# A change to a kernel

A Trainium2 kernel in raw Bass. Each change is traced through the code before it is run; then its result is given, and at the end why.

## The inputs

From the reference program:

~~~python
D_MODEL = 2048
BATCH = 1
SEQ = 512
DEPTH = 1
DEC_BATCH = 8
DEC_SEQ = 4
PAST_LEN = 4096
PAGE_SIZE = 128
D_MIX = D_MODEL
D_GLA = D_MIX // 2
GLA_HEADS = 4
GLA_DK = D_GLA // 2 // GLA_HEADS
GLA_DV = D_GLA // GLA_HEADS
GLA_RANK = 16
GLA_TAU = 16.0
GLA_CHUNK = 64
D_CONV = D_MIX // 4
CONV_W = 3
D_CM = D_MIX // 4
CM_HEADS = 4
CM_HD = D_CM // CM_HEADS
CM_CHUNK = 128
D_FF = ((8 * D_MODEL + 3 * 256 - 1) // (3 * 256)) * 256
EPS = 1e-6
IN_SIZES = (GLA_HEADS * GLA_DK, GLA_HEADS * GLA_DK, D_GLA, D_GLA, GLA_RANK,
            D_CONV, D_CONV, D_CONV, D_CM, D_CM)
D_IN = sum(IN_SIZES)
kernel_name = "hybrid_gla_shortconv_chunkmlp_step"
_drawn_inputs = setup_inputs
def setup_inputs(seed: int = 0) -> dict:
    key = jax.random.key(seed)
    ks = jax.random.split(key, 24)
    nrm = lambda k, s: jax.random.normal(k, s, dtype=jnp.float32)
    return {
        "x_prompt": nrm(ks[0], (BATCH, SEQ, D_MODEL)),
        "x_sample": nrm(ks[1], (DEC_BATCH, DEC_SEQ, D_MODEL)),
        "state_gla": nrm(ks[2], (DEPTH, DEC_BATCH, GLA_HEADS, GLA_DK, GLA_DV)),
        "state_conv": nrm(ks[3], (DEPTH, DEC_BATCH, CONV_W - 1, D_CONV)),
        "norm1_g": 1.0 + 0.05 * nrm(ks[4], (DEPTH, D_MODEL)),
        "w_in": nrm(ks[5], (DEPTH, D_MODEL, D_IN)) * D_MODEL ** -0.5,
        "w_a2": nrm(ks[6], (DEPTH, GLA_RANK, GLA_HEADS * GLA_DK)) * GLA_RANK ** -0.5,
        "b_a": 0.1 * nrm(ks[7], (DEPTH, GLA_HEADS * GLA_DK)),
        "gla_g": 1.0 + 0.05 * nrm(ks[8], (DEPTH, D_GLA)),
        "conv_w": nrm(ks[9], (DEPTH, CONV_W, D_CONV)) * CONV_W ** -0.5,
        "conv_b": 0.01 * nrm(ks[10], (DEPTH, D_CONV)),
        "cm_ln_g": 1.0 + 0.05 * nrm(ks[11], (DEPTH, D_CM)),
        "cm_ln_b": 0.01 * nrm(ks[12], (DEPTH, D_CM)),
        "cm_ws": 0.1 * nrm(ks[13], (DEPTH, CM_HEADS, CM_CHUNK, CM_CHUNK)),
        "cm_bs": 1.0 + 0.1 * nrm(ks[14], (DEPTH, CM_HEADS, CM_CHUNK)),
        "w_out": nrm(ks[15], (DEPTH, D_MIX, D_MODEL)) * D_MIX ** -0.5,
        "norm2_g": 1.0 + 0.05 * nrm(ks[16], (DEPTH, D_MODEL)),
        "w_gate": nrm(ks[17], (DEPTH, D_MODEL, D_FF)) * D_MODEL ** -0.5,
        "w_up": nrm(ks[18], (DEPTH, D_MODEL, D_FF)) * D_MODEL ** -0.5,
        "w_down": nrm(ks[19], (DEPTH, D_FF, D_MODEL)) * D_FF ** -0.5,
        "final_g": 1.0 + 0.05 * nrm(ks[20], (D_MODEL,)),
    }
def setup_inputs(seed=0):
    import zlib
    import numpy as np
    out = dict(_drawn_inputs(seed))
    spreads = {}
    factors = {'gla_g': 3.239, 'conv_b': 8.0, 'cm_ln_b': 5.759, 'cm_bs': 3.194, 'norm2_g': 2.826}
    for name, (base, spread) in spreads.items():
        noise = np.random.default_rng([zlib.crc32(name.encode()), seed]).standard_normal(out[name].shape)
        drawn = base * np.exp(spread * noise) if base else spread * noise
        out[name] = __import__('jax').numpy.asarray(drawn.astype(out[name].dtype))
    for name, factor in factors.items():
        out[name] = (out[name] * factor).astype(out[name].dtype)
    return out
~~~

## The kernel

This version passes the check below. Parts that the changes do not touch are left out, as marked.

~~~python
from contextlib import ExitStack
import concourse.bass as bass
from concourse import mybir
F32 = mybir.dt.float32
F32R = mybir.dt.float32r
I32 = mybir.dt.int32
ALU = mybir.AluOpType
ACT = mybir.ActivationFunctionType
P = 128
D = 2048
KT = D // P
TP = 512
DB, DS = 8, 4
TS = DB * DS
T = TP + TS
QB = P + DS
TH = T // 2
HEADS, DK, DV, RANK = 4, 128, 256, 16
CHUNK = 64
# ... lines 20 to 24 left out
T_Q, T_K, T_CV, T_CU, T_V, T_CONV, T_R, N_IN = 1, 5, 9, 13, 17, 25, 37, 45
HK = KT // 2
CH = HK * P
# ... lines 28 to 39 stand in the diff
C11, C22, C12, C21 = range(4)
PARTS = ((0, 0), (1, 1), (0, 1), (1, 0))
T_OF = (0, 3, 1, 2)
T_LAST = HK - 1
MIX_ORDER = list(range(HK, KT)) + list(range(HK))
# ... lines 45 to 55 left out
BLOCKS = tuple((a * TH + at, skip, w) for a in range(2)
# ... lines 57 to 61 left out
A_KINDS = ("var1", "z", "b", "mu", "var_cm", "vvt", "p", "s", "on")
V_KINDS = A_KINDS + ("kdt", "zc", "vt", "qs")
def mixer_plan():
# ... lines 65 to 70 left out
    order = [piece for c in sorted(plan) for piece in plan[c]]
    return plan, order
class Count:
    def __init__(self):
        self.n = 0
# ... lines 76 to 82 stand in the diff
            return ctx.enter_context(nc.sbuf_tensor(name, shape, dt))
        def sem(name):
            return ctx.enter_context(nc.semaphore(name))
# ... lines 86 to 93 left out
        w_hi = sb("w_hi", [P, RING, CH], F32R)
        w_lo = sb("w_lo", [P, RING, CH], F32R)
# ... lines 96 to 102 left out
        with ExitStack() as late:
            sg_hi = late.enter_context(nc.sbuf_tensor("sg_hi", [P, 3, HK, TH], F32R))
            sg_lo = late.enter_context(nc.sbuf_tensor("sg_lo", [P, 3, HK, TH], F32R))
            hst = late.enter_context(nc.sbuf_tensor("hst", [P, 4, T], F32))
            w_22 = late.enter_context(nc.sbuf_tensor("w_22", [P, CH], F32))
            w_12 = late.enter_context(nc.sbuf_tensor("w_12", [P, CH], F32))
            w_s = late.enter_context(nc.sbuf_tensor("w_s", [P, CH], F32))
        with ExitStack() as states:
# ... lines 111 to 116 stand in the diff
        vs4 = sb("vs4", [P, HEADS * DV], F32R)
        kd4 = sb("kd4", [P, HEADS * DK], F32R)
        S = sb("S", [P, HEADS, DV])
        with nc.sbuf_tensor("alw", [P, KT, P], F32R) as alw:
# ... lines 121 to 139 left out
        mxf = mix[:].rearrange("p k t -> p (k t)")
# ... lines 141 to 155 left out
        acc = [ctx.enter_context(nc.psum_tensor(f"acc{i}", [P, 2, 512], F32)) for i in range(2)]
        g01 = ctx.enter_context(nc.psum_tensor("g01", [P, 2, 512], F32))
        g23 = ctx.enter_context(nc.psum_tensor("g23", [P, 2, 512], F32))
        g = [g01[:, 0, :], g01[:, 1, :], g23[:, 0, :], g23[:, 1, :]]
        w_11, w_21 = w_raw[:, 0, :], w_raw[:, 1, :]
        pa, pb, pc, pd = acc[1], acc[0], g01, g23
        opf_hi, opf_lo = (o[:].rearrange("p k t -> p (k t)").rearrange("p (f k t) -> p f k t", f=4, k=HK)
                          for o in (op_hi, op_lo))
        xg = trf.rearrange("p (i b t) -> p i b t", i=HK, b=4)
        hid = tmp[:].rearrange("p a t -> p (a t)").rearrange("p (b t) -> p b t", b=4)
# ... lines 166 to 169 left out
        w_t = hsf[:, 4 * TH:4 * TH + CH]
# ... lines 171 to 176 stand in the diff
            return acc[t % 2][:, :, 0:TH]
# ... lines 178 to 183 left out
        w_landed = [sem(f"w_landed{i}") for i in range(RAW)]
        hi_ready = sem("hi_ready")
        lo_ready = sem("lo_ready")
# ... lines 187 to 189 left out
        op_h = sem("op_h")
        op_rdy = sem("op_rdy")
        sq_done = sem("sq_done")
        sq_add = sem("sq_add")
        chunk_done = sem("chunk_done")
        acc_free = sem("acc_free")
        inter = sem("inter")
        post_v = sem("post_v")
# ... lines 198 to 210 left out
        mix_done = sem("mix_done")
        s0_split_h = sem("s0_split_h")
        s0_split = sem("s0_split")
# ... lines 214 to 219 stand in the diff
        std_done = sem("std_done")
        rstd_ok = sem("rstd_ok")
        h_out = sem("h_out")
        h_in = [sem(f"h_in{i}") for i in range(BATCHES)]
# ... lines 224 to 228 left out
        t_rdy = sem("t_rdy")
# ... lines 230 to 256 left out
        stored = sem("stored")
        plan, order = mixer_plan()
        def number(piece):
            return order.index(piece) + 1
# ... lines 261 to 271 stand in the diff
            return PAIRS_H[(s - FT) // BATCHES]
        def block_of(s, idx):
            return (w_11, w_s[:], w_s[:], w_12[:], w_11 if s <= FT else w_t, w_s[:], w_22[:])[idx]
# ... lines 275 to 278 left out
        def _(sp):
            def load(slot, src, c, cols=CH):
                if not isinstance(c, int) or c >= 4:
                    sp.wait_ge(hi_ready, c - 3)
                    sp.wait_ge(lo_ready, c - 3)
                sp.dma_start(w_raw[:, slot % RAW, 0:cols], src).then_inc(w_landed[slot % RAW], 16)
# ... lines 285 to 292 left out
            for i in range(2, 8):
                load_x(i)
                if i in (3, 5):
                    load(4 + i // 4, w_in[2 + i // 4], 4 + i // 4)
            for dst, src in ((idn[:], ident), (triu[:], tri), (mA[:], maskA), (mS[2 * TS:], maskS), (bm[:], bmask),
# ... lines 298 to 303 stand in the diff
                sp.wait_ge(post_v, parts(V_KINDS, ("s", i + 2)))
                sp.dma_start(s0_dram(gla_s, i), S0[:, i % 2, :]).then_inc(s0_out[i % 2], 16)
            def load_s0(i, again=0):
                if again and i >= 2:
                    sp.wait_ge(s0_out[i % 2], 16 * (i // 2))
# ... lines 309 to 314 left out
            for c in range(6, C_OUT):
# ... lines 316 to 325 left out
                if c == S_AT[-1] + 8:
                    sp.wait_ge(post_v, parts(V_KINDS, ("p", PAIRS - 1)))
                    sp.dma_start(gla_p.rearrange("h d e -> d h e"), S[:]).then_inc(stored, 16)
                    sp.wait_ge(inter, number(("s", 9)))
# ... lines 330 to 335 stand in the diff
                elif pairs_of(s) == 4:
                    src = w_d4[4 * (s - FT - 2 * BATCHES) + j]
                else:
                    src = w_d3[4 * (s - FT) + j]
                if s == 0:
                    if j < 2:
                        sp.wait_ge(hi_ready, C_ST - 3 + j)
                        sp.wait_ge(lo_ready, C_ST - 3 + j)
# ... lines 344 to 347 left out
                else:
                    sp.wait_ge(lo_ready, split(NP * (s - 1) + 4 + j))
                sp.dma_start((w_11, w_21, w_22[:], w_12[:])[j][:, 0:columns(s)], src).then_inc(blk_in[j], 16)
            def spill_h(i):
                sp.wait_ge(acc_free, N_IN + 2 * i + 2)
                sp.dma_start(h_dram[:, 2 * i:2 * i + 2, :], hst[:, 2 * (i % 2):2 * (i % 2) + 2, :]).then_inc(h_out, 16)
            def spill_hidden(j):
                sp.wait_ge(hf_rdy, j + 1)
                for d, t in zip(hf_dram, (hf_hi, hf_lo)):
                    sp.dma_start(d.rearrange("f p j t -> p f j t")[:, :, j, :], t[:].bitcast(F32)).then_inc(hf_out, 16)
            def load_form(c, p):
                j, h, e = PAIR_AT[c], PAIRS_H[c], 4 * (c % 2)
                for d, t in zip(hf_dram, (form_hi, form_lo)):
                    sp.dma_start(t[p][:, e:e + h, :].bitcast(F32), d[HID_FORM[p], :, j:j + h, :])\
# ... lines 362 to 377 stand in the diff
            sp.wait_ge(mix_done, 8)
            sp.dma_start(conv_o, cst[:]).then_inc(stored, 16)
            for s in range(1, FT):
# ... lines 381 to 387 stand in the diff
                if s % 2 == 0 and s >= 4:
# ... lines 389 to 391 left out
            sp.wait_ge(hf_out, 32 * PAIRS_H[0])
# ... lines 393 to 458 left out
        def _(act):
            own, took = Count(), Count()
            def chain(ins):
                ins.then_inc(a_own, 1)
                act.wait_ge(a_own, own.up())
# ... lines 464 to 467 left out
            def split_hi(c, slot):
                act.wait_ge(w_landed[slot % RAW], landed(c, slot))
                if not isinstance(c, int) or c >= 6:
                    act.wait_ge(chunk_done, c - 3)
                nc.scalar.copy(w_hi[:, slot % RING, :], w_raw[:, slot % RAW, :]).then_inc(hi_ready, 1)
# ... lines 473 to 560 left out
            def evac(t):
                if T_CV <= t < T_V:
                    j = t - T_CV
                    take()
                    m = mix[:, 12 + j if t < T_CU else 4 + j, :]
                    nc.scalar.activation(m, m, ACT.Gelu).then_inc(gelu_done, 1)
# ... lines 567 to 581 stand in the diff
                if c % 2 and c > 5:
                    evac(c // 2)
# ... lines 584 to 586 left out
                if c == OSQ_AT:
                    act.wait_ge(post_v, parts(V_KINDS, ("s", 9)))
                    act.wait_ge(post_v, parts(V_KINDS, ("p", PAIRS - 1)))
                    out_squares(0)
# ... lines 591 to 599 stand in the diff
                nc.scalar.activation(tmp[:, n % 2, :], src, ACT.Square).then_inc(hsq_done, 1)
# ... lines 601 to 608 stand in the diff
                nc.scalar.copy(sg_hi[:, 1:3, i, :], xg[:, i, 2:4, :]).then_inc(sg_h, 1)
            def last_single_hi(i):
                act.wait_ge(xg_done, KT - 1 + i)
                b = slice(0, 1) if i == 0 else slice(1, 3)
# ... lines 613 to 619 stand in the diff
                return slice(s % 2, s % 2 + 1) if s < FT else slice(0, 2)
            def bank_read(s, piece):
                act.wait_ge(c_read, 4 * s + piece + (1 if s < FT else 5))
            def to_sbuf(out, bank, s, ready):
                nc.scalar.copy(out[:, sides(s)], bank[:, sides(s), 0:TH]).then_inc(ready, 1)
            def seed_d(s):
                bank_read(s, C21)
                nc.scalar.copy(pd[:, sides(s), 0:TH], pb[:, sides(s), 0:TH]).then_inc(seeded_d, 1)
# ... lines 628 to 667 left out
            def finish_part(i):
# ... lines 669 to 674 left out
                act.wait_ge(part_sq, i + 1)
# ... lines 676 to 701 stand in the diff
            form_t_hi(2, 0, HK, 3 * HK + 1)
# ... lines 703 to 746 left out
        def _(pe):
# ... lines 748 to 755 left out
            def chunk(c, slot, t, par, ks, start, stop, rhs_hi=op_hi, rhs_lo=op_lo, ready=None):
                pe.wait_ge(hi_ready, c - 1)
                pe.wait_ge(lo_ready, c - 1)
                if start and not isinstance(t, int) or start and t > 2:
                    pe.wait_ge(acc_free, t - 1)
                for j, k in enumerate(ks):
                    if ready is not None:
                        ready(k)
                    last = products(par, slot, j, k, start and j == 0, stop and j == len(ks) - 1, rhs_hi, rhs_lo)
                last.then_inc(chunk_done, 1)
# ... lines 766 to 801 left out
            def piece(kind, i):
# ... lines 803 to 903 left out
                last.then_inc(inter, 1)
            for c in range(3, C_OUT):
                if c > 3:
                    t, half = c // 2, c % 2
# ... lines 908 to 925 stand in the diff
                pe.wait_ge(lo_ready, c - 1)
                fresh = idx < 2
                for q in sides:
                    out = banks[idx][:, q, 0:TH]
                    at = (q * h if len(sides) > 1 else 0)
                    for j in range(h):
                        if ready is not None:
                            ready(j)
                        w_h = w_hi[:, slot, (at + j) * P:(at + j + 1) * P]
# ... lines 935 to 941 left out
            def quad(c, n, s, first=False, second=False):
                side = (n // NP) % 2
                for idx in range(NP):
# ... lines 945 to 948 left out
                            def ready(j):
                                if j == 0:
                                    pe.wait_ge(sg_rdy, T_LAST)
                                if j == T_LAST:
                                    pe.wait_ge(sg_rdy, T_LAST + 1)
# ... lines 954 to 963 left out
# ... lines 964 to 982 stand in the diff
                        nc.tensor.matmul(pd[:, 0, 0:TH], w_hi[:, C_ST % RING, 0:P], form_hi[0][:, 0, :], start=True,
                                         stop=True, skip_group_check=True)
# ... lines 985 to 1041 left out
        def _(dve):
            own, took = Count(), Count()
            def chain(ins):
                ins.then_inc(v_own, 1)
                dve.wait_ge(v_own, own.up())
            def take():
                dve.wait_ge(a_to_v, took.up())
            def f32(ap):
                return ap.bitcast(F32)
            def split_lo(c, slot):
                dve.wait_ge(hi_ready, c - 1)
                nc.vector.tensor_tensor(w_lo[:, slot % RING, :], w_raw[:, slot % RAW, :],
                                        f32(w_hi[:, slot % RING, :]), ALU.subtract).then_inc(lo_ready, 1)
# ... lines 1055 to 1307 left out
            def evac(t):
# ... lines 1309 to 1324 left out
                elif t < T_R:
# ... lines 1326 to 1333 left out
                    if part == 2:
                        nc.vector.tensor_tensor(mix[:, 8 + i, :], mix[:, 8 + i, :], tmp[:, 0, :], ALU.mult)\
                            .then_inc(mix_done, 1)
                else:
                    i = t - T_R
                    normalised(two(tmp[:, i % 2, :]), acc[t % 2])
                    dve.wait_ge(acc_free, t + 1)
                    dve.nop().then_inc(v_to_a, 1)
# ... lines 1342 to 1358 stand in the diff
                for kind, i in plan.get(c, ()):
                    if kind in V_KINDS:
                        post(kind, i)
                if c == OSQ_AT:
                    out_square_sum(0)
# ... lines 1364 to 1372 stand in the diff
                    dve.wait_ge(h_out, 8 * m - 16)
                nc.vector.tensor_tensor(two(hst[:, m % 4, :]), acc[(N_IN + m) % 2][:, :, 0:TH], two(trunk[:, m, :]),
                                        ALU.add).then_inc(acc_free, 1)
            def add_square(n):
                before = n + 1 if n < KT else n + 2
                dve.wait_ge(hsq_done, n + 1)
                dve.wait_ge(hsq_add, before)
                nc.vector.tensor_tensor(rstd[:], rstd[:], tmp[:, n % 2, :], ALU.add).then_inc(hsq_add, 1)
# ... lines 1381 to 1386 left out
            def forms(i):
                dve.wait_ge(xg_done, 2 * i + 2)
                dve.wait_ge(sg_h, i + 1)
                nc.vector.tensor_tensor(sg_lo[:, 0, i, :], xg[:, i, 0, :], f32(sg_hi[:, 0, i, :]), ALU.subtract)
                nc.vector.tensor_tensor(sg_lo[:, 1:3, i, :], xg[:, i, 2:4, :], f32(sg_hi[:, 1:3, i, :]), ALU.subtract)\
                    .then_inc(sg_rdy, 1)
                dve.wait_ge(sg_rdy, i + 1)
                differences(xg[:, i], t_made, 3 * i)
# ... lines 1395 to 1406 left out
            def form_t_lo(f, at, end, n):
                dve.wait_ge(t_hi, n)
                nc.vector.tensor_tensor(opf_lo[:, f, at:end], xg[:, at:end, T_OF[f], :], f32(opf_hi[:, f, at:end]),
                                        ALU.subtract).then_inc(t_rdy, 1)
# ... lines 1411 to 1510 left out
            def hidden_t_lo(q):
                dve.wait_ge(ht_hi, q // 2 + 1)
                nc.vector.tensor_tensor(hf_lo[:, 3:7, :], hid, f32(hf_hi[:, 3:7, :]), ALU.subtract).then_inc(hf_rdy, 1)
            dve.wait_ge(acc_free, N_IN)
            nc.vector.memset(rstd[:], 0.0).then_inc(hsq_add, 1)
            dve.wait_ge(x_back, 16 * 4)
# ... lines 1517 to 1537 stand in the diff
                    split_lo(c + 4, c + 4)
                else:
                    if c + 4 == C_ST:
                        sum_block(0, 0)
                    block_lo(0, c + 4 - C_ST)
# ... lines 1543 to 1568 stand in the diff
            sum_block(1, 1)
# ... lines 1570 to 1642 left out
            scale(1, pb, range(0, 4, 2))
            diagonal(0, 2)
# ... lines 1645 to 1651 stand in the diff
def kernel(**inputs):
    import numpy as np
# ... lines 1654 to 1658 left out
    def tiles(w):
        k, m = w.shape
        return w.reshape(2, k // P // 2, P, m // P, P).transpose(3, 0, 2, 1, 4).reshape(m // P * 2, P, -1)
    x = np.concatenate([a["x_prompt"].reshape(TP, D), a["x_sample"].reshape(TS, D)])
    w = a["w_in"][0]
    parts, at = [], 0
# ... lines 1665 to 1670 left out
    wo = a["w_out"][0].reshape(KT, P, D)[MIX_ORDER].reshape(D, D)
    def blocks(w):
        k, m = w.shape
        return w.reshape(k // (2 * P), 2, P, m // P, P).transpose(3, 1, 2, 0, 4).reshape(m // P * 2, P, -1)
# ... lines 1675 to 1682 stand in the diff
            (("norm1_g", D), ("norm2_g", D), ("final_g", D), ("gla_g", HEADS * DV), ("conv_w", 512), ("conv_b", 512),
             ("cm_ln_g", 512), ("cm_ln_b", 512)) for j in range(a[n].size // size)]
    ws = a["cm_ws"][0]
    wsbd = np.zeros((TS, 4, TS), ws.dtype)
# ... lines 1687 to 1689 left out
    tri = ((s <= t) & (s // CHUNK == t // CHUNK)) / 16.0
    tri_s = ((s <= t) & (s // DS == t // DS))[:, :TS] / 16.0
    arrays = {
# ... lines 1693 to 1702 stand in the diff
        "wsbd": wsbd,
        "bs": a["cm_bs"][0].reshape(4 * P),
# ... lines 1705 to 1708 left out
        "maskA": np.tile(s % CHUNK <= t[:, :CHUNK], (1, HEADS)).astype(np.int32),
        "maskS": np.tile(((s <= t) & (s // DS == t // DS))[:TS, :TS], (1, HEADS)).astype(np.int32),
# ... lines 1711 to 1725 left out
~~~

## The check

Each version is built for the chip and then run in the instruction-level simulator with its race detector on. The run must end, and the outputs must be finite and agree with the reference within bounds. A version can fail by a data race, a semaphore race, a deadlock, NaN or inf, wrong values, a read of memory that it has not written, or a refusal by the build. The simulator fills memory that was never written with NaN and refuses most reads of bytes that still belong to an earlier tile. The race detector takes semaphore waits and drains, with what follows from them, as order. Queue order serves between TensorE's matmuls and transposes, except in the row-tile case below; on another engine it does not order a compute instruction's write after an earlier compute instruction's read, whatever the distance. It also counts as data races, when nothing orders them, two engines on one PSUM bank and 32-partition quadrant, reads included; two matmuls from different row tiles of one tiling mode into one bank and quadrant; and two Pool instructions in which different Q7 cores both read or both write the same 16 partitions, the cores being counted from each operand's start partition. A wait on an engine's compute instruction covers its earlier compute instructions. Most reads of SBUF or PSUM bytes last written under another tensor's name are refused, padding included.

## Change 1, to the kernel above

~~~diff
--- before.py
+++ after.py
@@ -28,12 +28,14 @@
 RING = 4
 RAW = 2
 C_OUT = 2 * N_IN
-C_ST = C_OUT + 2 * KT
 NP = 7
+HP = HK // 2
 PAIRS_H = (3, 3, 4, 4, 4, 4)
 PAIR_AT = tuple(sum(PAIRS_H[:c]) for c in range(len(PAIRS_H)))
 NCH = len(PAIRS_H)
 BATCHES = KT // 4
+C_B = C_OUT + NP * BATCHES
+C_ST = C_B + KT
 NS = FT + NCH * BATCHES
 HID_FORM = (0, 3, 6, 1, 4, 2, 5)
 TAIL = NS - BATCHES
@@ -76,7 +78,7 @@
     def up(self):
         self.n += 1
         return self.n
-def build(nc, xT, w_alr, w_in, w_out, w_gu, w_d4, w_d3, vecs, wa2, wm, wsbd, bs, s0, cbuf, ident, tri, maskA, maskS,
+def build(nc, xT, w_alr, w_in, w_oa, w_out, w_gu, w_d4, w_d3, vecs, wa2, wm, wsbd, bs, s0, cbuf, ident, tri, maskA, maskS,
           bmask, yT, gla_p, gla_s, conv_o, cmv):
     with ExitStack() as ctx:
         def sb(name, shape, dt=F32):
@@ -111,6 +113,10 @@
             s0_hi = states.enter_context(nc.sbuf_tensor("s0_hi", [P, 2, 4 * DV], F32R))
             s0_lo = states.enter_context(nc.sbuf_tensor("s0_lo", [P, 2, 4 * DV], F32R))
             qm = states.enter_context(nc.sbuf_tensor("qm", [P, DB * QB + TS], F32R))
+        with ExitStack() as late:
+            late.enter_context(nc.sbuf_tensor("mix_head", [P, KT, T], F32))
+            fa_hi = late.enter_context(nc.sbuf_tensor("fa_hi", [P, 3, HP, TH], F32R))
+            fa_lo = late.enter_context(nc.sbuf_tensor("fa_lo", [P, 3, HP, TH], F32R))
         mix = sb("mix", [P, KT, T])
         kd = sb("kd", [P, 4, HEADS * DK])
         ov = sb("ov", [3 * TS, HEADS * DV])
@@ -171,6 +177,11 @@
         sq4 = [b.rearrange("p (q t) -> p q t", q=2) for b in (tmp[:, 0, :], tmp[:, 1, :], gate, up)]
         form_hi = (sg_hi[:, 0], opf_hi[:, 0], opf_hi[:, 1], sg_hi[:, 1], opf_hi[:, 2], sg_hi[:, 2], opf_hi[:, 3])
         form_lo = (sg_lo[:, 0], opf_lo[:, 0], opf_lo[:, 1], sg_lo[:, 1], opf_lo[:, 2], sg_lo[:, 2], opf_lo[:, 3])
+        mg = mxf[:, HK * T:].rearrange("p (i b t) -> p i b t", i=HP, b=4)
+        ta_hi, ta_lo = ([o[:, f // 2, HP * (f % 2):HP * (f % 2) + HP] for f in range(4)] for o in (opf_hi, opf_lo))
+        mixform_hi = (fa_hi[:, 0], ta_hi[0], ta_hi[1], fa_hi[:, 1], ta_hi[2], fa_hi[:, 2], ta_hi[3])
+        mixform_lo = (fa_lo[:, 0], ta_lo[0], ta_lo[1], fa_lo[:, 1], ta_lo[2], fa_lo[:, 2], ta_lo[3])
+        aside = hid.rearrange("p (q r) t -> p q r t", q=2)
         h_dram = nc.dram_tensor("h_dram", (P, KT, T), F32).ap()
         hf_dram = [nc.dram_tensor(f"hf_dram{i}", (NP, P, FT // 2, TH), F32).ap() for i in range(2)]
         def accv(t):
@@ -214,6 +225,18 @@
         s0_in = [sem(f"s0_in{i}") for i in range(2)]
         s0_out = [sem(f"s0_out{i}") for i in range(2)]
         x_back = sem("x_back")
+        blk_a_in = [sem(f"blk_a_in{i}") for i in range(4)]
+        fa_h = sem("fa_h")
+        fa_rdy = sem("fa_rdy")
+        ta_made = sem("ta_made")
+        ta_h = sem("ta_h")
+        ta_rdy = sem("ta_rdy")
+        sa_made = sem("sa_made")
+        seeded_a = sem("seeded_a")
+        p5_aside = sem("p5_aside")
+        u1_aside = sem("u1_aside")
+        seeded_da = sem("seeded_da")
+        ca_read = sem("ca_read")
         hsq_done = sem("hsq_done")
         hsq_add = sem("hsq_add")
         var_done = sem("var_done")
@@ -261,11 +284,17 @@
         def parts(kinds, piece):
             return sum(p[0] in kinds for p in order[:number(piece)])
         def landed(c, slot):
-            return c * 8 - 8 * (slot % RAW)
+            return (c if c < C_OUT else c - NP * BATCHES) * 8 - 8 * (slot % RAW)
         def done(n):
             return C_ST + n + 1
         def split(n):
             return C_ST + n - 1
+        def done_a(n):
+            return C_OUT + n + 1
+        def split_a(n):
+            return C_OUT + n - 1
+        def block_a(idx):
+            return (w_11, w_s[:], w_s[:], w_12[:], w_11, w_s[:], w_22[:])[idx]
         def rows(b):
             return trunk[:, 4 * b:4 * b + 4, :].rearrange("p (q r) (t c) -> p q r t c", r=2, t=2)
         def pairs_of(s):
@@ -298,6 +327,18 @@
                              (wa2s, wa2), (wmm, wm), (wsb[:], wsbd), (bsb, bs.partition_broadcast(P)),
                              (cbs[:], cbuf)):
                 sp.dma_start(dst, src).then_inc(mid_in, 16)
+            def load_mix_block(s, j):
+                if s == 0:
+                    if j < 2:
+                        sp.wait_ge(hi_ready, C_OUT - 3 + j)
+                        sp.wait_ge(lo_ready, C_OUT - 3 + j)
+                elif j % 2:
+                    sp.wait_ge(sa_made, 4 * s - 1 + j // 2)
+                    if s == 1 and j == 3:
+                        sp.wait_ge(lo_ready, split_a(3))
+                else:
+                    sp.wait_ge(lo_ready, split_a(NP * (s - 1) + 4 + j))
+                sp.dma_start((w_11, w_21, w_22[:], w_12[:])[j], w_oa[4 * s + j]).then_inc(blk_a_in[j], 16)
             def s0_dram(t, i):
                 return t[i // 2, i % 2]
             def store_s0(i):
@@ -330,6 +371,12 @@
                     for i in range(4):
                         sp.dma_start(trunk[:, 4 * i:4 * i + 4, :], xT[:, 4 * i:4 * i + 4, :]).then_inc(x_back, 16)
                 load(c, w_in[c - 2], c)
+                if c == C_OUT - 4:
+                    sp.wait_ge(stored, 16)
+                    for i in range(2):
+                        sp.wait_ge(s0_out[i], 16 * 4)
+                if c in (C_OUT - 3, C_OUT - 2):
+                    load_mix_block(0, c - C_OUT + 5)
             def load_block(s, j):
                 if s < FT:
                     src = w_gu[4 * s + j]
@@ -362,16 +409,19 @@
                         .then_inc(form_in[p], 16)
             def load_h(b):
                 sp.dma_start(trunk[:, 4 * b:4 * b + 4, :], h_dram[:, 4 * b:4 * b + 4, :]).then_inc(h_in[b], 16)
-            sp.wait_ge(stored, 16)
-            for i in range(2):
-                sp.wait_ge(s0_out[i], 16 * 4)
-            for c in range(C_OUT, C_ST):
-                load(c, w_out[c - C_OUT], c)
-                if c >= C_OUT + 10 and (c - C_OUT - 10) % 4 == 0:
-                    spill_h((c - C_OUT - 10) // 4)
+            load_mix_block(0, 0)
+            load_mix_block(0, 1)
+            for s in range(1, BATCHES):
+                for j in (1, 3, 0, 2):
+                    load_mix_block(s, j)
+            for c in range(C_B, C_ST):
+                load(c, w_out[c - C_B], c)
+                if c >= C_B + 7 and (c - C_B - 7) % 2 == 0:
+                    spill_h((c - C_B - 7) // 2)
                 if c in (C_ST - 4, C_ST - 3):
                     load_block(0, c - C_ST + 6)
             load_block(0, 0)
+            spill_h(5)
             load_block(0, 1)
             spill_h(6)
             spill_h(7)
@@ -381,7 +431,7 @@
                 for j in (1, 3, 0, 2):
                     load_block(s, j)
                 if s == 2:
-                    sp.wait_ge(t_rdy, 5)
+                    sp.wait_ge(t_rdy, 9)
                     sp.wait_ge(h_out, 16 * HK)
                     load_h(0)
                     load_h(1)
@@ -567,15 +617,59 @@
                 elif t >= T_R:
                     silu(t - T_R)
             def op_hi_tile(k):
-                act.wait_ge(mix_done, 8 if k < 8 else k + 1)
+                act.wait_ge(mix_done, k + 1)
+                act.wait_ge(chunk_done, C_OUT)
                 nc.scalar.copy(op_hi[:, k, :], mix[:, MIX_ORDER[k], :]).then_inc(op_h, 1)
+            def mix_single_hi():
+                act.wait_ge(mix_done, 8)
+                act.wait_ge(post_v, parts(V_KINDS, order[-1]))
+                act.wait_ge(inter, number(order[-1]))
+                act.wait_ge(stored, 16)
+                for i in range(2):
+                    act.wait_ge(s0_out[i], 16 * 4)
+                nc.scalar.copy(fa_hi[:, 0], mg[:, :, 0, :])
+                nc.scalar.copy(fa_hi[:, 1:3], mg[:, :, 2:4, :].rearrange("p i b t -> p b i t")).then_inc(fa_h, 1)
+            def mix_t_hi(f):
+                act.wait_ge(chunk_done, C_OUT - 1)
+                act.wait_ge(ta_made, 3)
+                nc.scalar.copy(ta_hi[f], mg[:, :, T_OF[f], :]).then_inc(ta_h, 1)
+            def seed_da(s):
+                nc.scalar.copy(pd[:, :, 0:TH], pb[:, :, 0:TH]).then_inc(seeded_da, 1)
+            def mix_block_hi(s, idx):
+                n = NP * s + idx
+                act.wait_ge(chunk_done, done_a(n - 4))
+                if idx == 1 and s >= 1:
+                    act.wait_ge(ca_read, 4 * (s - 1))
+                    seed_da(s - 1)
+                if idx == 4:
+                    act.wait_ge(acc_free, N_IN)
+                    if s:
+                        act.wait_ge(ca_read, 4 * (s - 1) + C22 + 1)
+                    nc.scalar.copy(pb[:, :, 0:TH], pa[:, :, 0:TH]).then_inc(seeded_a, 1)
+                if idx == 5:
+                    if s:
+                        act.wait_ge(ca_read, 4 * (s - 1) + C12 + 1)
+                    else:
+                        act.wait_ge(mix_done, KT)
+                    nc.scalar.copy(aside[:, :, 1, :], pc[:, :, 0:TH]).then_inc(p5_aside, 1)
+                if idx == 6:
+                    nc.scalar.copy(aside[:, :, 0, :], pb[:, :, 0:TH]).then_inc(u1_aside, 1)
+                if idx in (0, 3, 6):
+                    act.wait_ge(blk_a_in[(0, 0, 0, 3, 0, 0, 2)[idx]], 16 * (s + 1))
+                else:
+                    act.wait_ge(sa_made, 4 * s + (0, 1, 2, 0, 3, 4, 0)[idx])
+                nc.scalar.copy(w_hi[:, (C_OUT + n) % RING, :], block_a(idx)).then_inc(hi_ready, 1)
             for c in range(3, C_OUT):
                 act.wait_ge(chunk_done, c + 1)
-                if c == C_OUT - 1:
-                    evac(c // 2)
-                    for k in range(HK, KT):
-                        op_hi_tile(k)
-                    split_hi(c + 4, c + 4)
+                if c >= C_OUT - 4:
+                    if c % 2:
+                        evac(c // 2)
+                    mix_block_hi(0, c + 4 - C_OUT)
+                    if c == C_OUT - 4:
+                        mix_single_hi()
+                    if c == C_OUT - 2:
+                        for f in range(4):
+                            mix_t_hi(f)
                     continue
                 if c == 5:
                     early(qT[:, 1, :], accv(2))
@@ -591,9 +685,6 @@
                 split_hi(c + 4, c + 4)
                 if c + 2 in QS_AT:
                     split_s0_hi(QS_AT.index(c + 2))
-                if c == C_OUT - 2:
-                    for k in range(HK):
-                        op_hi_tile(k)
             def square(src, n):
                 if n >= 2:
                     act.wait_ge(hsq_add, n if n < KT else n + 1)
@@ -601,8 +692,6 @@
             def residual_out(m):
                 act.wait_ge(acc_free, N_IN + m + 1)
                 nc.scalar.mul(trunk[:, m, :], hst[:, m % 4, :], vec[:, V_G2 + m:V_G2 + m + 1]).then_inc(xg_done, 1)
-                if m < KT - 2:
-                    square(hst[:, m % 4, :], m)
             def single_hi(i):
                 act.wait_ge(xg_done, 2 * i + 2)
                 nc.scalar.copy(sg_hi[:, 0, i, :], xg[:, i, 0, :])
@@ -613,7 +702,7 @@
                 t = slice(0, 1) if i == 0 else slice(2, 4)
                 nc.scalar.copy(sg_hi[:, b, T_LAST, :], xg[:, T_LAST, t, :]).then_inc(sg_h, 1)
             def form_t_hi(f, at, end, made):
-                act.wait_ge(chunk_done, C_ST - 1 if f < 2 else C_ST)
+                act.wait_ge(chunk_done, C_B if f < 2 else C_ST)
                 act.wait_ge(t_made, made)
                 nc.scalar.copy(opf_hi[:, f, at:end], xg[:, at:end, T_OF[f], :]).then_inc(t_hi, 1)
             def sides(s):
@@ -676,26 +765,45 @@
                 for q in range(2):
                     m = KT - 4 + 2 * q + r
                     nc.scalar.mul(y[:, q, :], y[:, q, :], vec[:, V_GF + m:V_GF + m + 1]).then_inc(y_scaled, 1)
+            for s in range(BATCHES):
+                for idx in range(NP):
+                    if s or idx >= 4:
+                        mix_block_hi(s, idx)
+                    if s == 1:
+                        op_hi_tile(HK + idx)
+                    if s == 2 and idx == 0:
+                        op_hi_tile(KT - 1)
             load_tables(ACT.Sqrt)
-            for c in range(C_OUT, C_ST):
+            split_hi(C_B, C_B)
+            act.wait_ge(chunk_done, done_a(NP * BATCHES - 3))
+            act.wait_ge(ca_read, 4 * (BATCHES - 1))
+            seed_da(BATCHES - 1)
+            for c in range(C_B + 1, C_B + 4):
+                act.wait_ge(chunk_done, c - 3)
+                split_hi(c, c)
+            for c in range(C_B, C_ST):
                 act.wait_ge(chunk_done, c + 1)
-                i, s = divmod(c - C_OUT, 4)
-                if c == C_ST - 2:
-                    form_t_hi(0, 0, HK, 3 * T_LAST + 1)
-                if s % 2:
-                    residual_out(2 * i + s // 2)
-                if c in (C_ST - 3, C_ST - 1):
-                    last_single_hi(int(c == C_ST - 1))
+                m = c - C_B
+                residual_out(m)
+                if m >= KT - 2:
+                    last_single_hi(m - KT + 2)
                 if c + 4 < C_ST:
                     split_hi(c + 4, c + 4)
                 else:
                     block_hi(0, c + 4 - C_ST)
-                if s == 0 and i:
-                    single_hi(i - 1)
-                if c == C_ST - 3:
-                    square(hst[:, 2, :], KT - 2)
-                if c == C_ST - 2:
-                    form_t_hi(1, 0, T_LAST, 3 * T_LAST)
+                if m < KT - 1:
+                    square(hst[:, m % 4, :], m)
+                if m % 2 and m < KT - 2:
+                    single_hi(m // 2)
+                if m == 10:
+                    form_t_hi(0, 0, 4, 3 * 4)
+                    form_t_hi(1, 0, 4, 3 * 4)
+                if m == 13:
+                    form_t_hi(0, 4, 6, 3 * 6)
+                    form_t_hi(1, 4, 6, 3 * 6)
+                if m == KT - 2:
+                    form_t_hi(1, 6, T_LAST, 3 * T_LAST)
+                    form_t_hi(0, 6, HK, 3 * T_LAST + 1)
             form_t_hi(1, T_LAST, HK, 3 * T_LAST + 3)
             block_hi(0, 4)
             square(hst[:, 3, :], KT - 1)
@@ -908,18 +1016,51 @@
                     chunk(c, c, t, t, range(HK * half, HK * (half + 1)), half == 0, half == 1)
                 for kind, i in plan.get(c, ()):
                     piece(kind, i)
-            def op_ready(base):
-                def ready(k):
-                    if k % 2 == 0:
-                        pe.wait_ge(op_rdy, base + k + 2)
-                return ready
+            banks = (pa, pc, pb, pa, pb, pc, pd)
+            def mix_product(s, idx):
+                n = NP * s + idx
+                slot = (C_OUT + n) % RING
+                pe.wait_ge(hi_ready, C_OUT + n - 1)
+                pe.wait_ge(lo_ready, C_OUT + n - 1)
+                for q in range(2):
+                    out = banks[idx][:, q, 0:TH]
+                    for j in range(HP):
+                        at = (q * HP + j) * P
+                        w_h, w_l = w_hi[:, slot, at:at + P], w_lo[:, slot, at:at + P]
+                        x_h, x_l = mixform_hi[idx][:, j, :], mixform_lo[idx][:, j, :]
+                        for i, (w, x) in enumerate(((w_h, x_h), (w_h, x_l), (w_l, x_h))):
+                            last = nc.tensor.matmul(out, w, x, start=idx < 2 and j == 0 and i == 0,
+                                                    stop=j == HP - 1 and i == 2, skip_group_check=True)
+                last.then_inc(chunk_done, 1)
+            pe.wait_ge(fa_rdy, 1)
+            for s in range(BATCHES):
+                for idx in range(NP):
+                    if idx == 0 and s == 0:
+                        pe.wait_ge(acc_free, N_IN - 1)
+                        pe.wait_ge(hi_ready, C_OUT - 1)
+                        for q in range(2):
+                            nc.tensor.matmul(pd[:, q, 0:TH], w_hi[:, C_OUT % RING, 0:P], mixform_hi[0][:, 0, :],
+                                             start=True, stop=True, skip_group_check=True)
+                    elif idx == 0:
+                        pe.wait_ge(ca_read, 4 * (s - 1) + C11 + 1)
+                    elif idx == 1 and s:
+                        pe.wait_ge(ca_read, 4 * (s - 1) + C12 + 1)
+                    elif idx == 2:
+                        pe.wait_ge(seeded_a, s + 1)
+                    elif idx == 4:
+                        pe.wait_ge(u1_aside, s + 1)
+                    elif idx == 5:
+                        pe.wait_ge(p5_aside, s + 1)
+                    elif idx == 6:
+                        pe.wait_ge(seeded_da, s + 1)
+                    if s == 0 and idx in (1, 2, 4, 6):
+                        pe.wait_ge(ta_rdy, (1, 2, 4, 6).index(idx) + 1)
+                    mix_product(s, idx)
+            pe.wait_ge(op_rdy, KT + HK)
             with pe.Fori(0, KT // 2) as i:
-                for s in range(4):
-                    half = s % 2
-                    chunk(i * 4 + (C_OUT + s), C_OUT + s, i * 2 + (N_IN + s // 2), N_IN + s // 2,
-                          range(HK * half, HK * (half + 1)), half == 0, half == 1,
-                          ready=op_ready(KT) if s < 2 else None)
-            banks = (pa, pc, pb, pa, pb, pc, pd)
+                for s in range(2):
+                    pe.wait_ge(ca_read, 4 * (BATCHES - 1) + (C11, C22)[s] + 1)
+                    chunk(i * 2 + (C_B + s), C_B + s, i * 2 + (N_IN + s), N_IN + s, range(HK, KT), True, True)
             def product(c, n, sides, h, e=0, ready=None):
                 slot, idx = (C_ST + n) % RING, n % NP
                 pe.wait_ge(hi_ready, c - 1)
@@ -964,19 +1105,17 @@
                     if second and idx == 1:
                         pe.wait_ge(std_done, 1)
                     if first and idx == 1:
-                        pe.wait_ge(t_rdy, 1)
+                        pe.wait_ge(t_rdy, 6)
                     if first and idx == 2:
                         def ready(j):
-                            if j == 0:
-                                pe.wait_ge(t_rdy, 2)
                             if j == T_LAST:
-                                pe.wait_ge(t_rdy, 3)
+                                pe.wait_ge(t_rdy, 7)
                     if first and idx in (3, 5):
                         pe.wait_ge(sg_rdy, T_LAST + 2)
                     if first and idx == 4:
-                        pe.wait_ge(t_rdy, 4)
+                        pe.wait_ge(t_rdy, 8)
                     if first and idx == 6:
-                        pe.wait_ge(t_rdy, 5)
+                        pe.wait_ge(t_rdy, 9)
                     if first and idx == 0:
                         pe.wait_ge(hi_ready, C_ST - 1)
                         pe.wait_ge(sg_rdy, 1)
@@ -1342,17 +1481,85 @@
                     dve.wait_ge(silu_r, i + 1)
                     nc.vector.tensor_tensor(mix[:, i, :], mix[:, i, :], tmp[:, i % 2, :], ALU.mult)\
                         .then_inc(mix_done, 1)
+            def mix_block_lo(s, idx):
+                n = NP * s + idx
+                slot = (C_OUT + n) % RING
+                dve.wait_ge(hi_ready, split_a(n))
+                nc.vector.tensor_tensor(w_lo[:, slot, :], block_a(idx), f32(w_hi[:, slot, :]), ALU.subtract)\
+                    .then_inc(lo_ready, 1)
+            def mix_sum(s, i):
+                if i == 0:
+                    dve.wait_ge(blk_a_in[1], 16 * (s + 1))
+                    dve.wait_ge(blk_a_in[2], 16 * (s + 1))
+                    if s:
+                        dve.wait_ge(lo_ready, split_a(NP * s - 2))
+                    out, x, y, op = w_s, w_21, w_22, ALU.add
+                elif i == 1:
+                    dve.wait_ge(lo_ready, split_a(NP * s + 1))
+                    out, x, y, op = w_s, w_s, w_11, ALU.subtract
+                elif i == 2:
+                    out, x, y, op = w_11, w_11, w_21, ALU.subtract
+                else:
+                    dve.wait_ge(blk_a_in[3], 16 * (s + 1))
+                    dve.wait_ge(lo_ready, split_a(NP * s + 2))
+                    out, x, y, op = w_s, w_12, w_s, ALU.subtract
+                nc.vector.tensor_tensor(out[:, :], x[:, :], y[:, :], op).then_inc(sa_made, 1)
+            def mix_forms():
+                dve.wait_ge(fa_h, 1)
+                nc.vector.tensor_tensor(fa_lo[:, 0], mg[:, :, 0, :], f32(fa_hi[:, 0]), ALU.subtract)
+                for b in (1, 2):
+                    last = nc.vector.tensor_tensor(fa_lo[:, b], mg[:, :, b + 1, :], f32(fa_hi[:, b]), ALU.subtract)
+                last.then_inc(fa_rdy, 1)
+                dve.wait_ge(fa_rdy, 1)
+                nc.vector.tensor_tensor(mg[:, :, 0:2, :], mg[:, :, 1::2, :], mg[:, :, 0:2, :], ALU.subtract)\
+                    .then_inc(ta_made, 1)
+                dve.wait_ge(ta_made, 1)
+                nc.vector.tensor_tensor(mg[:, :, 3, :], mg[:, :, 3, :], mg[:, :, 0, :], ALU.subtract).then_inc(ta_made, 1)
+                dve.wait_ge(ta_made, 2)
+                nc.vector.tensor_tensor(mg[:, :, 2, :], mg[:, :, 2, :], mg[:, :, 3, :], ALU.subtract).then_inc(ta_made, 1)
+            def mix_t_lo(f):
+                dve.wait_ge(ta_h, f + 1)
+                nc.vector.tensor_tensor(ta_lo[f], mg[:, :, T_OF[f], :], f32(ta_hi[f]), ALU.subtract).then_inc(ta_rdy, 1)
+            def mix_outputs(s, piece):
+                y = rows(s)
+                dve.wait_ge(chunk_done, done_a(NP * s + (3, 4, 5, 6)[piece]))
+                if piece == C11:
+                    out, bank = y[:, :, 0, 0, :], pa
+                elif piece == C22:
+                    dve.wait_ge(seeded_da, s + 1)
+                    out, bank = y[:, :, 1, 1, :], pb
+                elif piece == C12:
+                    out, bank = y[:, :, 0, 1, :], pc
+                else:
+                    out, bank = y[:, :, 1, 0, :], pd
+                nc.vector.tensor_tensor(out, out, bank[:, :, 0:TH], ALU.add).then_inc(ca_read, 1)
+            def mix_summands(s):
+                y = rows(s)
+                dve.wait_ge(ca_read, 4 * s + C22 + 1)
+                dve.wait_ge(u1_aside, s + 1)
+                dve.wait_ge(p5_aside, s + 1)
+                chain(nc.vector.tensor_tensor(y[:, :, :, 1, :], y[:, :, :, 1, :], aside, ALU.add))
             def op_lo_tile(k):
-                dve.wait_ge(op_h, KT + k + 1)
+                dve.wait_ge(op_h, HK + k + 1)
                 nc.vector.tensor_tensor(op_lo[:, k, :], mix[:, MIX_ORDER[k], :], f32(op_hi[:, k, :]), ALU.subtract)\
                     .then_inc(op_rdy, 1)
             for c in range(3, C_OUT):
                 dve.wait_ge(chunk_done, c + 1)
-                if c == C_OUT - 1:
-                    evac(c // 2)
-                    for k in range(HK, KT):
-                        op_lo_tile(k)
-                    split_lo(c + 4, c + 4)
+                if c >= C_OUT - 4:
+                    if c % 2:
+                        evac(c // 2)
+                    if c == C_OUT - 4:
+                        mix_sum(0, 0)
+                    mix_block_lo(0, c + 4 - C_OUT)
+                    if c == C_OUT - 4:
+                        mix_forms()
+                    if c == C_OUT - 3:
+                        mix_sum(0, 1)
+                        mix_sum(0, 2)
+                    if c == C_OUT - 2:
+                        mix_sum(0, 3)
+                        for f in range(4):
+                            mix_t_lo(f)
                     continue
                 if c % 2 and c > 5:
                     evac(c // 2)
@@ -1364,9 +1571,6 @@
                 split_lo(c + 4, c + 4)
                 if c + 2 in QS_AT:
                     split_s0_lo(QS_AT.index(c + 2))
-                if c == C_OUT - 2:
-                    for k in range(HK):
-                        op_lo_tile(k)
             def residual(m):
                 dve.wait_ge(acc_free, N_IN + m)
                 if m % 2 == 0 and m >= 4:
@@ -1517,21 +1721,51 @@
             dve.wait_ge(stored, 16)
             for i in range(2):
                 dve.wait_ge(s0_out[i], 16 * 4)
-            for c in range(C_OUT, C_ST):
+            for s in range(BATCHES):
+                for idx in range(NP):
+                    if idx == 0 and s:
+                        mix_outputs(s - 1, C11)
+                    if idx == 1 and s:
+                        mix_outputs(s - 1, C12)
+                    if idx == 2 and s:
+                        mix_outputs(s - 1, C21)
+                    if s or idx >= 4:
+                        mix_block_lo(s, idx)
+                    if idx == 0 and s:
+                        mix_outputs(s - 1, C22)
+                        mix_sum(s, 0)
+                        mix_summands(s - 1)
+                    if idx == 1 and s:
+                        mix_sum(s, 1)
+                        mix_sum(s, 2)
+                    if idx == 3 and s:
+                        mix_sum(s, 3)
+                    if s == 1:
+                        op_lo_tile(HK + idx)
+                    if s == 2 and idx == 0:
+                        op_lo_tile(KT - 1)
+            last = BATCHES - 1
+            split_lo(C_B, C_B)
+            mix_outputs(last, C11)
+            split_lo(C_B + 1, C_B + 1)
+            mix_outputs(last, C22)
+            mix_summands(last)
+            split_lo(C_B + 2, C_B + 2)
+            mix_outputs(last, C12)
+            split_lo(C_B + 3, C_B + 3)
+            mix_outputs(last, C21)
+            dve.wait_ge(ca_read, 4 * BATCHES)
+            for c in range(C_B, C_ST):
                 dve.wait_ge(chunk_done, c + 1)
-                i, s = divmod(c - C_OUT, 4)
-                m = 2 * i + s // 2
-                if c == C_ST - 2:
-                    form_t_lo(0, 0, HK, 1)
-                if s % 2:
-                    residual(m)
-                if m == KT - 2 and s % 2:
+                m = c - C_B
+                residual(m)
+                if m == KT - 2:
                     dve.wait_ge(acc_free, N_IN + KT - 1)
                     dve.nop().then_inc(c_read, 1)
-                if c == C_ST - 1:
+                if m == KT - 1:
                     break
-                if c == C_ST - 3:
-                    forms(i - 1)
+                if m == KT - 2:
+                    forms(m // 2 - 1)
                     last_single_lo(0)
                     last_difference(0, 1, 0, 1)
                 if c + 4 < C_ST:
@@ -1543,26 +1777,35 @@
                     if c + 4 == C_ST + 1:
                         sum_block(0, 1)
                         sum_block(0, 2)
-                if s == 1 and i and c < C_ST - 3:
-                    forms(i - 1)
-                if s % 2 == 0 and m:
+                if m:
                     add_square(m - 1)
+                if m % 2 == 0 and 0 < m < KT - 2:
+                    forms(m // 2 - 1)
+                if m == 10:
+                    form_t_lo(0, 0, 4, 1)
+                    form_t_lo(1, 0, 4, 2)
+                if m == 13:
+                    form_t_lo(0, 4, 6, 3)
+                    form_t_lo(1, 4, 6, 4)
+                if m == KT - 2:
+                    form_t_lo(1, 6, T_LAST, 5)
+                    form_t_lo(0, 6, HK, 6)
             dve.wait_ge(acc_free, N_IN + KT)
             dve.nop().then_inc(c_read, 7)
-            form_t_lo(1, 0, T_LAST, 2)
             last_single_lo(1)
             last_difference(1, 3, 1, 2)
             last_difference(3, 3, 0, 3)
             last_difference(2, 2, 3, 4)
-            form_t_lo(1, T_LAST, HK, 3)
+            form_t_lo(1, T_LAST, HK, 7)
             block_lo(0, 3)
             block_lo(0, 4)
             sum_block(0, 3)
-            form_t_lo(2, 0, HK, 4)
+            form_t_lo(2, 0, HK, 8)
             block_lo(0, 5)
+            add_square(KT - 2)
             add_square(KT - 1)
             block_lo(0, 6)
-            form_t_lo(3, 0, HK, 5)
+            form_t_lo(3, 0, HK, 9)
             block_lo(1, 0)
             sum_block(1, 0)
             block_lo(1, 1)
@@ -1645,7 +1888,7 @@
             scale(1, pb, range(4, NV_OUT, 2))
             dve.wait_ge(factor_psum, 3)
             scale(0, pc, range(0, NV_OUT, 2))
-INS = ("xT", "w_alr", "w_in", "w_out", "w_gu", "w_d4", "w_d3", "vecs", "wa2", "wm", "wsbd", "bs", "s0", "cbuf",
+INS = ("xT", "w_alr", "w_in", "w_oa", "w_out", "w_gu", "w_d4", "w_d3", "vecs", "wa2", "wm", "wsbd", "bs", "s0", "cbuf",
        "ident", "tri", "maskA", "maskS", "bmask")
 OUTS = (("yT", (P, KT, T)), ("gla_p", (HEADS, DK, DV)), ("gla_s", (HEADS, 2, P, 4 * DV)),
         ("conv_o", (P, 4, 2 + 2 * DB)), ("cmv", (P, 4, TS)))
@@ -1675,8 +1918,7 @@
     gu = np.stack([a["w_gate"][0].reshape(D, FT, P), a["w_up"][0].reshape(D, FT, P)], axis=2).reshape(D, 2 * DFF)
     wgu = blocks(gu)[np.arange(4 * FT).reshape(FT, 4)[:, [0, 2, 3, 1]].reshape(-1)]
     wd = a["w_down"][0].reshape(FT // 2, 2, P, BATCHES, 2, 2, P)
-    def down_blocks(c):
-        part = wd[PAIR_AT[c]:PAIR_AT[c] + PAIRS_H[c]]
+    def down_blocks(part):
         y = np.stack([part[:, k, :, :, :, r, :] for r, k in ((0, 0), (1, 0), (1, 1), (0, 1))])
         return y.transpose(3, 0, 2, 4, 1, 5).reshape(4 * BATCHES, P, -1)
     cols = [feature_major(a[n].reshape(-1, size))[:, :, j] for n, size in
@@ -1693,10 +1935,11 @@
         "xT": feature_major(x),
         "w_alr": wal.reshape(KT, P, RANK).transpose(1, 0, 2),
         "w_in": win,
-        "w_out": tiles(wo),
+        "w_oa": down_blocks(wo[:D // 2].reshape(HP, 2, P, BATCHES, 2, 2, P)),
+        "w_out": tiles(wo)[1::2],
         "w_gu": wgu,
-        "w_d4": np.concatenate([down_blocks(c) for c in range(2, NCH)]),
-        "w_d3": np.concatenate([down_blocks(c) for c in range(2)]),
+        "w_d4": np.concatenate([down_blocks(wd[PAIR_AT[c]:PAIR_AT[c] + PAIRS_H[c]]) for c in range(2, NCH)]),
+        "w_d3": np.concatenate([down_blocks(wd[PAIR_AT[c]:PAIR_AT[c] + PAIRS_H[c]]) for c in range(2)]),
         "vecs": np.concatenate(cols, axis=1),
         "wa2": np.concatenate([a["w_a2"][0], a["w_a2"][0], a["b_a"][:1]]),
         "wm": ws.transpose(2, 0, 1).reshape(P, 4 * P),
~~~

### Trace

1. Hunks in order.
 - Constants: `C_B = C_OUT + NP * BATCHES` = 90+28 = 118, `C_ST` = 134, `HP` = 4.
 - `build` gains `w_oa`.
 - A `late` stack adds `mix_head`, `fa_hi`, `fa_lo`.
 - Views: `mg` (mix 8..15), `ta_hi`/`ta_lo` in `op_hi`/`op_lo`, `aside` in `tmp`.
 - Twelve semaphore names: `blk_a_in`, `fa_*`, `ta_*`, `sa_made`, `seeded_a`, `p5_aside`, `u1_aside`, `seeded_da`, `ca_read`.
 - `landed`, `done_a`, `split_a`, `block_a`.
 - SP: `load_mix_block`, earlier `stored`/`s0_out` waits, `w_out` halved, spills re-timed.
 - ACT: `mix_single_hi`, `mix_t_hi`, `mix_block_hi`, seeds, last four w_in trips rewritten.
 - PE: `mix_product` over pa..pd, then 16 single-chunk outputs.
 - DVE: `mix_block_lo`, `mix_sum`, `mix_forms`, `mix_outputs`, `mix_summands`, re-timed `form_t_lo`.
 - Host: `w_oa`, halved `w_out`, `down_blocks(part)`.

2. Ring and landing counts. 90, 118 and 134 are all 2 mod 4, so ring slots continue. Chunk 118 waits `landed` = (118-28)*8 = 720 = 45*16; even slots loaded c=2..88 (44) plus 118. The count closes. `load(118)` waits `hi_ready`, `lo_ready` >= 115, which is chunk 116 (s=3, idx 5). The last reader of w_11, idx 4, is chunk 115, so the load is ordered.

3. Space. Late offsets from the common base: sg_hi 0..26112, sg_lo ..52224, hst ..60928, w_22 ..65024, w_12 ..69120, w_s ..73216. The new stack: mix_head 34816, fa_hi 13056 (to 47872), fa_lo 13056 (to 60928). fa_lo ends exactly at w_22, and the peak does not exceed the earlier late stack. fa covers kd, ov, vs4, kd4, S and the start of S0. `mix_single_hi` waits for `post_v` and `inter` of `order[-1]`, `stored` 16 and both `s0_out` 64 before writing. The tensors from lines 121-139 under w_22, w_12 and w_s are left out, so their last readers cannot be checked.

4. op_hi overlay. Does ta overwrite tiles that a chunk still reads? ta uses `opf` f=0,1, that is tiles 0..7. `mix_t_hi` waits `chunk_done` 89, so only chunk 89 remains, reading ks 8..15. `op_hi_tile(8..15)` waits `chunk_done` 90. Counts: the initial 16 `op_h`, then DVE waits 8+8+1 = 17 for k=8; PE waits `op_rdy` 24. All agree. `form_t_hi` for f<2 waits C_B, after the last mix product. Closed.

5. PSUM. PE waits `acc_free` 44 for pa (t=43), and ACT waits 45 before copying pa into pb (t=44 was there). idx 2 accumulates into pb with start False: its columns 0:TH were written by the t=44 matmuls, so the bits are set, and the Trainium skill's PSUM page says a ScalarE write leaves them alone. pd gets bits from the dummy start=True matmul, once; later batches keep them set. pb reuse: `seed_da` reads pb, DVE C22 waits `seeded_da`, and ACT's next pa-to-pb copy waits `ca_read` C22+1. Ordered.

6. Deadlock question, s=0 to 1. PE idx 4 waits `u1_aside` 1, from ACT idx 6, which needs chunk idx 2 done and `p5_aside`; ACT idx 5 needs `sa_made` 4, from `mix_sum(0,3)` in the DVE trip c=88. PE idx 6 waits `seeded_da` 1, which ACT issues at s=1 idx 1 after chunk idx 4; before that, ACT s=1 idx 0 needs only chunk idx 3 and the reloaded w_11. DVE's C22 waits that same seed, and ACT seeds before waiting `sa_made` 5. No cycle. The `plan` posts are skipped for c>=86 on ACT and DVE; `mixer_plan` is left out, so whether any piece falls there is not visible.

7. Block loads. s=1: j=1 waits `sa_made` 3 (w_21's last reader is sum 2); j=3 waits 4 and `split_a(3)`. j=0 waits `split_a(4)`, the reader of w_11; j=2 waits `split_a(6)`. Middle trip s=2: j=1 waits 7, j=3 waits 8, where sum 3 follows idx 3's low split on DVE. Last trip s=3 has the same shape. Closed.

8. `mix_sum`, one write at a time.
 - i=0 for s>=1 writes w_s after `dve.wait_ge(lo_ready, split_a(NP * s - 2))`, DVE's own idx 5 read of w_s. Ordered.
 - i=1 writes w_s after `split_a(NP * s + 1)`, the idx 1 read. Ordered.
 - i=3 writes w_s after `split_a(NP * s + 2)`, the idx 2 read. Ordered.
 - i=2: `out, x, y, op = w_11, w_11, w_21, ALU.subtract`, with no wait at all. Who last read w_11? The idx 0 splits, covered by i=1's wait; and i=1 itself: `out, x, y, op = w_s, w_s, w_11, ALU.subtract`, issued immediately before.

9. Does anything order that pair? At c=87: `mix_sum(0, 1)` then `mix_sum(0, 2)`. The first increments `sa_made` to 2, but DVE waits on no `sa_made` value, and there is no `chain` or drain between them. So VectorE reads all 1024 columns of w_11 in one instruction and writes the same columns in the next, with only queue order between. The check states that off TensorE, queue order does not order a write after an earlier read, at any distance. It repeats at s=1, 2, 3, idx 1, where the calls are again adjacent. ACT's waits on `sa_made` come later and cannot order the write back. The body of the older `sum_block` is left out, so it neither excuses nor condemns the pattern.

10. Other in-place DVE work. `mix_forms` waits `fa_rdy` 1 before overwriting mg, then `ta_made` 1 and 2 between differences. `mix_summands` uses `chain` before C12 and C21 add into trunk. These carry the very waits that `mix_sum` i=2 lacks.

11. aside. ACT writes it at s=0 idx 5 after `mix_done` 16, when the last user of tmp in w_in is done; at s>=1 after `ca_read` C12+1, which follows DVE's `mix_summands`. The later `square` into tmp follows `acc_free` from residual(0), after the last chained summands. Closed.

12. Weighing. The counts, overlays, banks and block loads close where printed. The unordered pair in step 9 occurs on every schedule at the first batch. The values would probably come out right, but the race detector should report a write after read on w_11 between `mix_sum(0,1)` and `mix_sum(0,2)`. The unseen plan and left-out tensors are lesser risks. A data race is forecast.

Verdict before the run: it fails with a data race (chance of passing: 30 in 100).

### Result

The version failed with a data race.

~~~text
RaceCondition: Single-core race (core 0)
READ(w_hi) without proper synchronization with prior op WRITE(w_hi) which is Activation instruction #272, but this READ is only synchronized with Activation instructions through #270.
Prior Instruction I-2063 : ACT TensorCopy wait:S[chunk_done]>=119 out=[dt.float32r@w_hi_set+2048:[[4096, 128], [1, 1024]]] in=[dt.float32@w_raw_set:[[2048, 128], [1, 1024]]]  update:S[hi_ready]++1
Current Instruction I-10239 :  PE Matmult wait:S[acc_free]>=R[PE_tmp_10236] out=[dt.float32@acc1_set:[[1024, 128], [1, 272]]] in=[dt.float32r@op_hi_set+4352:[[8704, 128], [1, 272]], dt.float32r@w_hi_set+2048:[[4096, 128], [1, 128]]] start_tensor_calc=True stop_tensor_calc=False tile_size=(128, 128) tile_position=(0, 0) 
~~~

## Trying a fix

The message names a PE Matmult reading `w_hi` at offset 2048, ring slot 2, into `acc1`; the prior writer is ACT instruction #272, which waits for `chunk_done` 119. `split_hi` waits for c - 3, so #272 splits chunk 122. Step 2 checks the ring constants but misses the loop. `pe.Fori(0, KT // 2)` advances two chunks a trip, while `chunk` gets the constant slots `C_B + s`, always 118 and 119, slots 2 and 3. In trip 1 chunk 120 should read slot 0, yet it reads slot 2 after waiting for `hi_ready` 119, whereas #272 raises it to 121. The changed `for s in range(2):` broke the old four-slot period. A repair must match slots to chunks; four chunks a trip do so and keep the accumulator parity. A later wait would multiply the wrong weights.

~~~diff
--- before.py
+++ after.py
@@ -1058,8 +1058,9 @@
                     mix_product(s, idx)
             pe.wait_ge(op_rdy, KT + HK)
-            with pe.Fori(0, KT // 2) as i:
-                for s in range(2):
-                    pe.wait_ge(ca_read, 4 * (BATCHES - 1) + (C11, C22)[s] + 1)
-                    chunk(i * 2 + (C_B + s), C_B + s, i * 2 + (N_IN + s), N_IN + s, range(HK, KT), True, True)
+            with pe.Fori(0, KT // 4) as i:
+                for s in range(4):
+                    if s < 2:
+                        pe.wait_ge(ca_read, 4 * (BATCHES - 1) + (C11, C22)[s] + 1)
+                    chunk(i * 4 + (C_B + s), C_B + s, i * 4 + (N_IN + s), N_IN + s, range(HK, KT), True, True)
             def product(c, n, sides, h, e=0, ready=None):
                 slot, idx = (C_ST + n) % RING, n % NP
~~~

Four trips of four still issue chunks 118 to 133 and outputs 45 to 60. Slots now run 2, 3, 0, 1, matching both split engines, and even and odd outputs keep their banks. The `ca_read` waits 13 and 14 precede the first use of each bank. The adjacent `mix_sum` pair of step 9 stays unwaited, though the run passed it without a report. The main risk is a later fault in the re-timed form, square and spill code, parts of which are unseen. Chance of passing: 77 in 100.

The patched version failed with a semaphore race.

~~~text
SemaphoreRace: DVE (I-17459) waits for semaphore $167 h_out >= 16, which can be met by SP (I-450) (incremented it to 16) and also by SP (I-458) (incremented it to 32): on hardware the wait may pass after either.
~~~

### A second try, on top of the first

The slot fault is gone; the run shows a second one that it hid. `residual(4)` waits for `h_out` 8 * 4 - 16 = 16, meant for spill 0 of `hst`. SP I-450 brings 16, I-458, the next spill, 32. The re-timed loop issues spill 1 after `load(C_B + 9)`, which needs the split of chunk C_B + 7, made by DVE in trip 3; `spill_h(1)` needs `acc_free` N_IN + 4, given by `residual(3)`. Neither follows `residual(4)`, nor is spill 0 awaited, so spill 1's early increments can fill the count of 16 before spill 0 has landed. Every spill 1 to 6 has this gap. Waiting for `residual(2 * i + 2)`, whose own wait counts the i earlier spills, orders spill i behind it. `spill_h` is the one place that mends all; spill 7 keeps N_IN + KT, already late enough.

~~~diff
--- before.py
+++ after.py
@@ -397,5 +397,5 @@
                 sp.dma_start((w_11, w_21, w_22[:], w_12[:])[j][:, 0:columns(s)], src).then_inc(blk_in[j], 16)
             def spill_h(i):
-                sp.wait_ge(acc_free, N_IN + 2 * i + 2)
+                sp.wait_ge(acc_free, N_IN + (min(2 * i + 3, KT) if i else 2))
                 sp.dma_start(h_dram[:, 2 * i:2 * i + 2, :], hst[:, 2 * (i % 2):2 * (i % 2) + 2, :]).then_inc(h_out, 16)
             def spill_hidden(j):
~~~

Spills 1 to 6 now follow the `h_out` wait that each could have met early; no wait precedes spill 0, and spill 7 is unchanged. No cycle appears: before spill i, SP has issued loads through C_B + 2 * i + 7 or all of them, so `residual(2 * i + 2)` needs nothing behind the spill, and `spill_h(6)` follows both last block loads. What remains is a later hidden fault, in the feed-forward entry or the unwaited `mix_sum` pair. Chance of passing: 76 in 100.

The patched version passed the check.

The pass confirms both repairs: neither the slot fault nor the `h_out` race is reported. The patched version was not run on a chip. By the code each repair cures its fault. Spills 1 to 6 now wait for one more output; only the whole set was tested, and the message showed the gap for spill 1 alone. `mix_sum(s, 2)` still overwrites `w_11` unwaited; a wait for `sa_made` 4 * s + 2 would order it.

## Why change 1 failed

By the code, a loop body emitted once with constant slots must advance whole turns of `RING`; four chunks a trip did so before. On a chip 8 of 16 chunks take another block's weights, whatever the timing (not run). By the check, an increment that a wait did not count but that could meet it in place of a counted one must follow the wait or the counted ones.

The trace in hindsight. The race was forecast by a wrong cause: steps 8 and 9 blamed `w_11` in `mix_sum`. Step 12's "the race detector should report a write after read on w_11" is false: no run reported it, and the patched version passed with `mix_sum` unchanged. Why that pair is accepted is not printed.

Step 2's "so ring slots continue" is false for the PE loop. Step 12's "The values would probably come out right" fails likewise: the `Fori` was never run by hand.

Step 1 lists the re-timed spills, but no step traces their `h_out` waits, so the second fault was missed as well. Step 12's "The counts, overlays, banks and block loads close where printed" is too wide for that reason: the printed waits on `h_out` do not close.

Steps 3 and 6 left doubts on left-out lines; the pass shows no report from them.

To carry over. When a loop whose body is emitted once is re-unrolled, check that the chunks per trip are a multiple of every ring indexed by a constant slot in that body, here two chunks against `RING = 4`. When DMAs that share a semaphore are re-timed, check that each starts either after every wait that does not count it, or after the completion of the DMAs that such a wait counts.
